# A change to a kernel

A Trainium2 kernel in Tile. Each change is traced through the code before it is run; then its result is given, and at the end why.

## The inputs

From the reference program:

~~~python
D_MODEL = 1024
BATCH = 1
SEQ = 1024
DEPTH = 1
DEC_BATCH = 8
DEC_SEQ = 16
PAST_LEN = 1024
CHUNK = 64
Q_BLOCK = 128
HG_HEADS = 4
HG_DK = 128
HG_DV = 128
MLA_HEADS = 4
MLA_NOPE = 128
MLA_ROPE = 64
MLA_V = 128
Q_LORA = 384
KV_LORA = 256
ROPE_THETA = 10000.0
MLA_SCALE = (MLA_NOPE + MLA_ROPE) ** -0.5
MIX_WIDTH = HG_HEADS * HG_DV + MLA_HEADS * MLA_V
IN_WIDTH = 2 * HG_HEADS * HG_DK + 2 * HG_HEADS * HG_DV + Q_LORA + KV_LORA + MLA_ROPE
D_FF = 2816
CONV_W = 3
EPS = 1e-6
kernel_name = 'hymba_hgrn2_mla_convglu_adaln_stream_step'
_drawn_inputs = setup_inputs
def setup_inputs(seed: int = 0) -> dict:
    key = jax.random.key(seed)
    ks = jax.random.split(key, 26)
    D = D_MODEL
    L = DEPTH
    def nrm(k, shape, scale):
        return jax.random.normal(k, shape, jnp.float32) * scale
    return {
        'x_prompt': nrm(ks[0], (BATCH, SEQ, D), 1.0),
        'x_sample': nrm(ks[1], (DEC_BATCH, DEC_SEQ, D), 1.0),
        'c_prompt': nrm(ks[2], (BATCH, D), 1.0),
        'c_sample': nrm(ks[3], (DEC_BATCH, D), 1.0),
        'cache_kv_latent': nrm(ks[4], (L, DEC_BATCH, PAST_LEN, KV_LORA), 1.0),
        'cache_k_rope': nrm(ks[5], (L, DEC_BATCH, PAST_LEN, MLA_ROPE), 1.0),
        'state_hgrn': nrm(ks[6], (L, DEC_BATCH, HG_HEADS, HG_DK, HG_DV), 0.5),
        'state_ffn_conv': nrm(ks[7], (L, DEC_BATCH, CONV_W - 1, D_FF), 1.0),
        'w_ada': nrm(ks[8], (L, D, 6 * D), 0.5 * D ** -0.5),
        'b_ada': nrm(ks[9], (L, 6 * D), 0.01),
        'norm_mix_gain': 1.0 + nrm(ks[10], (L, D), 0.02),
        'w_in': nrm(ks[11], (L, D, IN_WIDTH), D ** -0.5),
        'hg_lb_logits': nrm(ks[12], (L + 1, HG_HEADS * HG_DK), 0.1),
        'hg_norm_gain': 1.0 + nrm(ks[13], (L, HG_DV), 0.02),
        'mla_q_norm_gain': 1.0 + nrm(ks[14], (L, Q_LORA), 0.02),
        'mla_kv_norm_gain': 1.0 + nrm(ks[15], (L, KV_LORA), 0.02),
        'w_uq': nrm(ks[16], (L, Q_LORA, MLA_HEADS * (MLA_NOPE + MLA_ROPE)), Q_LORA ** -0.5),
        'w_uk': nrm(ks[17], (L, KV_LORA, MLA_HEADS, MLA_NOPE), KV_LORA ** -0.5),
        'w_uv': nrm(ks[18], (L, KV_LORA, MLA_HEADS, MLA_V), KV_LORA ** -0.5),
        'w_out': nrm(ks[19], (L, MIX_WIDTH, D), MIX_WIDTH ** -0.5),
        'norm_ffn_gain': 1.0 + nrm(ks[20], (L, D), 0.02),
        'w_up': nrm(ks[21], (L, D, 2 * D_FF), D ** -0.5),
        'conv_w': nrm(ks[22], (L, CONV_W, D_FF), CONV_W ** -0.5),
        'conv_b': nrm(ks[23], (L, D_FF), 0.01),
        'w_down': nrm(ks[24], (L, D_FF, D), D_FF ** -0.5),
        'final_norm_gain': 1.0 + nrm(ks[25], (D,), 0.02),
    }
def setup_inputs(seed=0):
    import zlib
    import numpy as np
    out = dict(_drawn_inputs(seed))
    spreads = {}
    factors = {'cache_kv_latent': 5.074,
     'cache_k_rope': 8.0,
     'norm_mix_gain': 2.996,
     'hg_norm_gain': 8.0,
     'mla_q_norm_gain': 8.0,
     'mla_kv_norm_gain': 3.011,
     'w_uq': 2.827,
     'w_uk': 3.138,
     'norm_ffn_gain': 8.876,
     'conv_b': 37.322,
     'final_norm_gain': 7.757}
    for name, (base, spread) in spreads.items():
        noise = np.random.default_rng([zlib.crc32(name.encode()), seed]).standard_normal(out[name].shape)
        drawn = base * np.exp(spread * noise) if base else spread * noise
        out[name] = __import__('jax').numpy.asarray(drawn.astype(out[name].dtype))
    for name, factor in factors.items():
        out[name] = (out[name] * factor).astype(out[name].dtype)
    return out
~~~

## The kernel

This version passes the check below. Parts that the changes do not touch are left out, as marked.

~~~python
import math
from contextlib import ExitStack
from itertools import chain
import numpy as np
import concourse.bacc as bacc
import concourse.bass as bass
import concourse.tile as tile
from concourse import mybir
from concourse.bass_utils import run_bass_kernel_spmd
F32 = mybir.dt.float32
F32R = mybir.dt.float32r
U8 = mybir.dt.uint8
# ... lines 13 to 15 left out
P = 128
DM = 1024
SEQ = 1024
NB = 8
DS = 16
NSMP = NB * DS
T = SEQ + NSMP
PAST = 1024
HH = 4
QL = 384
KVL = 256
ROPE = 64
DFF = 2816
NFF = DFF // P
EPS = 1e-6
SCALE = (128 + 64) ** -0.5
HSCALE = 128 ** -0.5
KT = DM // P
# ... lines 34 to 39 stand in the diff
SH1, SC1, G1, SH2, SC2, G2 = range(6)
ADA_BLOCKS = (
    [((SC1, i), (SH1, i)) for i in range(8)]
    + [((G1, 2 * i), (G1, 2 * i + 1)) for i in range(4)]
    + [((SC2, i), (SH2, i)) for i in range(8)]
    + [((G2, 2 * i), (G2, 2 * i + 1)) for i in range(4)]
)
V_BADA = 0
V_GMIX = 48
V_GFFN = 56
V_GFIN = 64
V_QG = 72
V_KVG = 75
V_HGG = 77
V_LB = 78
# ... lines 55 to 60 stand in the diff
    s = np.arange(P) % 32
    t = np.arange(32)
    for i, h in enumerate(LEVELS):
        if h == 0:
            ok = s[:, None] == t[None, :]
        else:
            ok = (
                (s[:, None] // (2 * h) == t[None, :] // (2 * h))
                & ((s[:, None] // h) % 2 == 0)
                & ((t[None, :] // h) % 2 == 1)
            )
        m[:, i] = ok
    return m
def _rope_tables():
    half = ROPE // 2
    inv = (10000.0 ** (-np.arange(half) / half)).astype(np.float32)
    pos = np.concatenate([np.arange(SEQ), np.tile(PAST + np.arange(DS), NB)]).astype(np.float32)
    ang = (pos[None, :] * inv[:, None]).astype(np.float32)
    cos = np.cos(ang.astype(np.float64)).astype(np.float32)
    sin = np.sin(ang.astype(np.float64)).astype(np.float32)
    return np.tile(cos, (4, 1)), np.concatenate([-sin, sin, -sin, sin], 0)
def layout(i):
# ... lines 83 to 85 left out
    x = np.concatenate([g["x_prompt"].reshape(SEQ, DM), g["x_sample"].reshape(NSMP, DM)], 0)
    r = {"x": c(x.T.reshape(KT, P, T))}
    cc = np.zeros((32, DM), f)
    cc[0] = g["c_prompt"][0]
    cc[1:9] = g["c_sample"]
    r["c"] = c(cc.T.reshape(KT, P, 32).transpose(1, 0, 2))
    wa = g["w_ada"][0].reshape(KT, P, 6, KT, P)
    r["w_ada"] = c(np.stack([
        np.concatenate([wa[:, :, m, j].transpose(1, 0, 2) for m, j in b], -1) for b in ADA_BLOCKS
    ]))
    w = g["w_in"][0]
    def unit(a):
        return a.reshape(a.shape[0] // P, P, a.shape[1]).transpose(1, 0, 2)
    def cols(a, o, n=P):
        return unit(a[:, o:o + n])
    kp = w[:, 2688:2752]
    r["w_in"] = c(np.stack(
        [cols(w, o + P * h) for h in range(HH) for o in (512, 1536, 0)]
        + [cols(w, 2048 + P * j) for j in range(5)]
        + [unit(np.concatenate([kp, kp], 1))]
    ))
    r["w_hi"] = c(np.stack([cols(w, 1024 + 256 * p, 256) for p in range(2)]))
# ... lines 108 to 116 left out
    r["lat"] = c(lat.reshape(NB, 8, P, KVL).transpose(0, 2, 1, 3))
    r["latT"] = c(lat.reshape(NB, PAST, 2, P).transpose(0, 3, 2, 1))
    r["kpeT"] = c(g["cache_k_rope"][0].transpose(0, 2, 1).reshape(NB // 2, P, PAST))
    r["st_h"] = c(g["state_hgrn"][0].transpose(1, 2, 0, 3))
    r["st_c"] = c(g["state_ffn_conv"][0].reshape(NB, 2, NFF, P).transpose(3, 2, 0, 1))
    wo = g["w_out"][0]
    r["w_out"] = c(np.stack([cols(wo, P * d) for d in range(KT)]))
    wu = g["w_up"][0]
    r["w_up"] = c(np.stack([np.stack([cols(wu, P * j), cols(wu, DFF + P * j)]) for j in range(NFF)]))
    r["w_down"] = c(g["w_down"][0].reshape(NFF, P, DM))
    def ch(a):
        return a.reshape(-1, P).T
# ... lines 129 to 137 left out
    blk = np.arange(P)[:, None] // DS
    bm = np.concatenate([blk % 4 == np.arange(4), blk % 2 == np.arange(2)], 1).astype(f)
    r["cst"] = c(np.concatenate([np.eye(P, dtype=f), np.ones((P, P), f), sel, bm], 1))
# ... lines 141 to 144 left out
OUTS = {
    "y": (KT, P, T),
    "lat_o": (2, P, T),
    "kpe_o": (ROPE, T),
    "sp_o": (HH, P, P),
    "ss_o": (HH, P, NB, P),
    "cv_o": (P, NFF, 9, 2),
}
def unlayout(o):
    y = o["y"].reshape(DM, T).T
    lat = o["lat_o"].reshape(KVL, T).T
    kpe = o["kpe_o"].T
    cv = o["cv_o"].transpose(2, 3, 1, 0).reshape(9, 2, DFF)
    c = np.ascontiguousarray
    return (
        c(y[:SEQ]).reshape(1, SEQ, DM),
        c(y[SEQ:]).reshape(NB, DS, DM),
        c(lat[:SEQ]).reshape(1, 1, SEQ, KVL),
        c(kpe[:SEQ]).reshape(1, 1, SEQ, ROPE),
        c(o["sp_o"]).reshape(1, 1, HH, P, P),
        c(cv[:1]).reshape(1, 1, 2, DFF),
        c(lat[SEQ:]).reshape(1, NB, DS, KVL),
        c(kpe[SEQ:]).reshape(1, NB, DS, ROPE),
        c(o["ss_o"].transpose(2, 0, 1, 3)).reshape(1, NB, HH, P, P),
        c(cv[1:]).reshape(1, NB, 2, DFF),
    )
class Layer:
    def __init__(self, tc, I, O, ctx):
# ... lines 173 to 183 stand in the diff
        return f"{s}{self.n}"
    def u(self, shape=(P, T), dt=F32, s="u"):
        return self.up.tile(list(shape), dt, tag="u", bufs=24, name=self.name(s))
    def b(self, shape=(P, T), dt=F32, s="b"):
        return self.up.tile(list(shape), dt, tag="b", bufs=12, name=self.name(s))
    def s(self, shape, dt=F32):
        return self.up.tile(list(shape), dt, tag="s", bufs=6, name=self.name("s"))
    def t(self, n=1, k="t"):
# ... lines 192 to 197 stand in the diff
        for _ in range(n):
            self.advance(self.bg)
        for _ in range(2):
            self.advance(self.slow)
    def advance(self, gens):
        for g in list(gens):
            if next(g, self) is self:
                gens.remove(g)
    def drain(self, gens=None):
        while gens or (gens is None and self.bg):
            self.advance(gens or self.bg)
    def wload(self, src, shape, eng=None, new=None):
        nc = self.nc
        w = new or self.w
        raw, hi, lo = w(shape), w(shape, F32R), w(shape, F32R)
        nc.sync.dma_start(raw, src)
        if eng == "both":
            with self.tc.high_priority():
                nc.scalar.copy(hi, raw)
                nc.vector.tensor_sub(lo[:, :7], raw[:, :7], hi[:, :7].bitcast(F32))
                nc.gpsimd.tensor_sub(lo[:, 7:], raw[:, 7:], hi[:, 7:].bitcast(F32))
            return hi, lo
# ... lines 220 to 227 stand in the diff
    def mm3(self, out, w, x, start, stop):
        mm = self.nc.tensor.matmul
        mm(out, lhsT=w[0], rhs=x[0], start=start, stop=False)
        mm(out, lhsT=w[0], rhs=x[1], start=False, stop=False)
        mm(out, lhsT=w[1], rhs=x[0], start=False, stop=stop)
    def rstd(self, r, v, l):
        nc = self.nc
        nc.scalar.activation(l, v, AF.Ln)
        nc.scalar.activation(r, l, AF.Exp, scale=-0.5)
        nc.vector.tensor_mul(l, r, r)
        nc.vector.scalar_tensor_tensor(l, v, -0.5, l, op0=ALU.mult, op1=ALU.mult)
        nc.vector.scalar_tensor_tensor(r, l, 1.5, r, op0=ALU.add, op1=ALU.mult)
    def ms(self, v, sq, n, tag="bg"):
        nc = self.nc
        w = sq.shape[-1]
        for o in range(0, w, 512):
            m = min(512, w - o)
            p = self.ps(tag)
            nc.tensor.matmul(p[:, :m], lhsT=self.ones, rhs=sq[:, o:o + m], start=True, stop=True)
            nc.vector.tensor_scalar(v[:, o:o + m], p[:, :m], 1.0 / n, EPS, op0=ALU.mult, op1=ALU.add)
    def explog(self):
        self.tc.keep_in_program_order(self.nc.scalar.preload_act_table_set("natural_log_exp_and_others"))
    def constants(self):
        nc, I = self.nc, self.I
        self.vec = self.const([P, NV])
        cst = self.const([P, 2 * P + 24])
        self.ident, self.ones = cst[:, :P], cst[:, P:2 * P]
        self.sel, self.of4, self.of2 = cst[:, 2 * P:2 * P + 18], cst[:, 2 * P + 18:2 * P + 22], cst[:, 2 * P + 22:]
        self.msk = self.const([P, len(LEVELS), 32], U8)
        self.mod = self.const([P, 6, KT, 9])
        self.sc = [self.const([P, KT, 32]) for _ in range(2)]
        self.explog()
# ... lines 260 to 262 left out
        nc.vector.tensor_copy(self.ones_r, one.to_broadcast([P, P]))
        self.ct = self.s([P, KT, 32])
        nc.sync.dma_start(self.ct, I["c"])
        self.xs = [self.b(s="x") for _ in range(KT)]
        for kt in range(KT):
            nc.sync.dma_start(self.xs[kt][:, :TG], I["x"][kt, :, :TG])
            if kt == 2:
                nc.sync.dma_start(cst, I["cst"])
        nc.sync.dma_start(self.vec, I["vecs"])
    def prepare(self):
        nc, I = self.nc, self.I
# ... lines 274 to 276 left out
        nc.scalar.activation(sg, self.ct[:, :, :9], AF.Exp, scale=-1.0)
# ... lines 278 to 281 left out
        V = self.vec
        nc.vector.tensor_scalar_add(V[:, V_BADA + 8 * SC1:V_BADA + 8 * SC1 + 8], V[:, V_BADA + 8 * SC1:V_BADA + 8 * SC1 + 8], 1.0)
        nc.vector.tensor_scalar_add(V[:, V_BADA + 8 * SC2:V_BADA + 8 * SC2 + 8], V[:, V_BADA + 8 * SC2:V_BADA + 8 * SC2 + 8], 1.0)
        nc.vector.tensor_scalar_mul(V[:, V_QG:V_QG + 3], V[:, V_QG:V_QG + 3], SCALE)
        a, b = V[:, V_LB:V_LB + 4], V[:, V_LB + 4:V_LB + 8]
# ... lines 287 to 301 left out
    def ada_load(self, b, new=None):
# ... lines 303 to 313 left out
    def ada_out(self, part, bs):
# ... lines 315 to 319 left out
        res = self.ps("bg")
        for j in range(2):
            nc.tensor.matmul(res[:, 9 * n * j:9 * n * (j + 1)], lhsT=sb[:, P * j:P * j + P], rhs=self.sel[:, :9 * n], start=True, stop=True)
        for q, b in enumerate(bs):
            for j, (m, i) in enumerate(ADA_BLOCKS[b]):
                bias = self.vec[:, V_BADA + 8 * m + i:V_BADA + 8 * m + i + 1]
# ... lines 326 to 334 left out
        part = self.ps("bg")
# ... lines 336 to 343 left out
                part = part or self.ps("bg")
                self.ada_mm(part, self.sc[i], w, i == 0, i == 1)
            yield from self.ada_out(part, (b, b + 1))
    def smod(self, m, i):
        return self.mod[:, m, i, 1:9].unsqueeze(2).to_broadcast([P, NB, DS])
    def modulate(self, t, kt, sc, sh, lo, hi):
        nc = self.nc
        n = min(hi, SEQ) - lo
        if n > 0:
            nc.scalar.activation(t[:, :n], t[:, :n], AF.Identity, bias=self.mod[:, sh, kt, 0:1], scale=self.mod[:, sc, kt, 0:1])
        if hi > SEQ:
            v = t[:, n:].rearrange("p (b t) -> p b t", t=DS)
            nc.vector.tensor_mul(v, v, self.smod(sc, kt))
            nc.vector.tensor_add(v, v, self.smod(sh, kt))
    def front(self):
        nc, I = self.nc, self.I
        cs = [slice(TG * g, TG * g + TG) for g in range(NTG)]
        xs = self.xs
        h = self.h = [(self.u(dt=F32R, s="hh"), self.u(dt=F32R, s="hl")) for _ in range(KT)]
        r = {}
        def load(g):
            for kt in range(KT):
                nc.sync.dma_start(xs[kt][:, cs[g]], I["x"][kt, :, cs[g]])
        def weight(src, shape, new):
            raw, hi, lo = [f(shape, t) for f, t in zip(new, (F32, F32R, F32R))]
# ... lines 369 to 375 left out
        def stats(g):
            c = cs[g]
            p = self.ps("bg")
            l = self.s([P, TG])
            for kt in range(KT):
                if g == 0:
                    sq = l if kt == KT - 1 else self.s([P, TG])
# ... lines 383 to 397 left out
        def prep(kt, g):
# ... lines 399 to 410 left out
        W, wa = [], []
# ... lines 412 to 439 left out
            banks += [self.ps("mm") for _ in range(4)] + [self.ps("bg") for _ in range(2)]
# ... lines 441 to 475 left out
        outs = [self.u(s="po") for _ in range(3)]
        vs = [self.u([P, NT, P], s="v") for _ in range(2)]
# ... lines 478 to 490 left out
            b = [self.ps("mm") for _ in range(3)]
# ... lines 492 to 504 left out
                p = self.ps("mm")
# ... lines 506 to 509 left out
    def fill(self):
        while self.queue and len(self.ahead) < 2:
            self.ahead.append(self.wload(*self.queue.pop(0)))
    def next_weight(self):
        self.fill()
        w = self.ahead.pop(0)
        self.fill()
        return w
    def unit(self, j, scale=None, steps=4, new=None):
# ... lines 519 to 533 left out
    def vpair(self, pr, steps=3):
        nc = self.nc
        ws = [self.next_weight() for _ in range(2)]
        vs = [self.u([P, NT, P], s="v") for _ in range(2)]
# ... lines 538 to 549 left out
    def hgrn(self, hd, hf, hg, hq, v):
        nc, I = self.nc, self.I
        s0 = self.b([P, NB, P], s="s0")
        nc.sync.dma_start(s0, I["st_h"][hd])
        f, gate = self.b(s="f"), self.b(s="gate")
# ... lines 555 to 569 left out
        for li, h in enumerate(LEVELS + (32,)):
# ... lines 571 to 573 left out
            else:
                X = self.b(s="X")
# ... lines 576 to 593 left out
            pb = self.ps("bg")
# ... lines 595 to 608 left out
            pv = pb[:, :32 * nt].rearrange("p (j t) -> p j t", t=32)
# ... lines 610 to 616 left out
        X = self.b([P, 8, 2, 64], s="X")
# ... lines 618 to 630 left out
        pb = self.ps("bg")
# ... lines 632 to 642 left out
            pb = self.ps("bg")
# ... lines 644 to 649 left out
            pb = self.ps("bg")
# ... lines 651 to 664 left out
        pu = [self.ps("bg") for _ in range(2)]
# ... lines 666 to 672 left out
        pb = self.ps("bg")
# ... lines 674 to 680 left out
        ot, sq = self.b(s="ot"), self.b(s="sq")
# ... lines 682 to 684 left out
            pb = self.ps("bg")
# ... lines 686 to 701 left out
            p = self.ps("bg")[:, :TG]
# ... lines 703 to 710 left out
    def phase_b(self):
        self.mix = [self.dp.tile([P, T], F32, name=self.name("mix")) for _ in range(8)]
        vs = [None] * HH
        units = [(self.I["w_in"][j], [P, KT, P]) for j in range(18)]
        pair = [(self.I["w_hi"][1, :, 4 * i:4 * i + 4], [P, 4, 256]) for i in range(2)]
        self.queue = units[3:9] + pair + units[9:18]
        self.ahead = []
        for hd in range(HH):
            if hd == 0:
                (hf, hg, hq), vs[:2] = self.front()
            else:
                hf, hg, hq = self.unit(3 * hd), self.unit(3 * hd + 1), self.unit(3 * hd + 2, HSCALE)
            if hd == 2:
                vs[2:] = self.vpair(1)
            self.drain()
# ... lines 726 to 728 left out
    def normed(self, tiles, g, n):
        nc, V = self.nc, self.vec
        acc, sq = self.b(s="acc"), self.b(s="sq")
# ... lines 732 to 801 left out
    def mla_in(self):
        nc, I, V = self.nc, self.I, self.vec
        cq = [self.unit(12 + j, steps=3) for j in range(3)]
        lat = []
        self.drain()
# ... lines 807 to 809 left out
        self.cos, self.sin = self.b(s="cos"), self.b(s="sin")
# ... lines 811 to 813 left out
        lat.append(self.unit(15, steps=2, new=self.b))
        lat.append(self.unit(16, steps=2, new=self.b))
        self.drain()
        self.bg.append(self.latent_kv(lat))
        kp = self.unit(17, steps=2)
        self.drain()
# ... lines 820 to 823 left out
        order = (4, 0, 1, 2, 3, 5)
        wq = {}
        for n, u in enumerate(order):
            if n % 2 == 0:
                pr = order[n:n + 2]
                raw, hi, lo = self.w([P, 2, 3, P]), self.w([P, 2, 3, P], F32R), self.w([P, 2, 3, P], F32R)
# ... lines 830 to 835 left out
            if n == 3:
                self.wuk, self.wuv = [], []
                for a, m in ((self.wuk, "w_uk"), (self.wuv, "w_uv")):
                    raw, hi, lo = self.w([P, 2, 512]), self.u([P, 2, 512], F32R), self.u([P, 2, 512], F32R)
# ... lines 840 to 847 left out
            else:
                new = self.u if u == 4 else self.b
                raw = new(s="qr")
# ... lines 851 to 867 left out
    def keys(self, pr):
        nc = self.nc
        K = []
# ... lines 871 to 882 left out
        V = []
# ... lines 884 to 898 left out
        for p, _ in pieces:
# ... lines 900 to 916 left out
    def scores(self, h, pj, K):
        nc, mm = self.nc, self.nc.tensor.matmul
# ... lines 919 to 921 left out
        for i in (2 * pj, 2 * pj + 1):
# ... lines 923 to 927 left out
            pieces = []
# ... lines 929 to 942 left out
    def weights_t(self, pj, Ps):
# ... lines 944 to 946 left out
        for k in range(0, nk, 2):
            pb = self.ps("bg")
            last = k == nk - 2
# ... lines 950 to 962 left out
        po = self.ps("bg")
# ... lines 964 to 975 left out
    def sample_mla(self):
        nc, I, mm = self.nc, self.I, self.nc.tensor.matmul
# ... lines 978 to 981 left out
            p = self.ps("bg")
# ... lines 983 to 987 left out
        p = self.ps("bg")
# ... lines 989 to 991 left out
        for pr in range(NB // 2):
            bs = (2 * pr, 2 * pr + 1)
# ... lines 994 to 1021 left out
            new = self.s([P, DS])
            pb = self.ps("bg")
# ... lines 1024 to 1027 left out
                ps.append(self.ps("bg"))
# ... lines 1029 to 1037 left out
            for o in range(2):
                nc.scalar.activation(pt[:, 512 * o:512 * o + 512], ps[o], AF.Exp, bias=mx[0], accum_out=ls[o])
            for j, b in enumerate(bs):
                r = slice(64 * j, 64 * j + 64)
                nc.scalar.activation(pt[r, PAST + DS * b:PAST + DS * b + DS], new[r], AF.Exp, bias=mx[0][r], accum_out=ls[2][r])
# ... lines 1043 to 1050 left out
            for o in range(0, NT, 4):
                m = min(4, NT - o)
                pb = self.ps("bg")
                for j in range(m):
                    with self.tc.high_priority():
                        nc.tensor.transpose(pb[:, P * j:P * j + P], pt[:, P * (o + j):P * (o + j) + P], self.ident)
                nc.scalar.copy(PT[:, o:o + m], pb[:, :P * m].rearrange("p (j t) -> p j t", t=P))
            yield
            po = self.ps("bg")
            for k in range(NT):
                for j in range(2):
                    rhs = ln if k == 8 else ln_[j][k // 4][:, k % 4]
                    mm(po[64 * j:64 * j + 64, :KVL], lhsT=PT[:, k, 64 * j:64 * j + 64], rhs=rhs, start=k == 0, stop=k == NT - 1, tile_position=(0, 64 * j))
# ... lines 1064 to 1066 left out
            pb = self.ps("bg")
            for c in range(2):
                nc.tensor.transpose(pb[:, P * c:P * c + P], ol[:, P * c:P * c + P], self.ident)
            for j, b in enumerate(bs):
                for c in range(2):
                    nc.scalar.copy(ql[:, c, b], pb[:, P * c + 64 * j:P * c + 64 * j + 64].rearrange("p (h t) -> p h t", t=DS))
            yield
        wv = self.u([P, 2, 512], s="wv")
        nc.sync.dma_start(wv, I["w_uv"])
        pb = self.ps("bg")
        for h in range(HH):
            for c in range(2):
                mm(pb[:, P * h:P * h + P], lhsT=wv[:, c, P * h:P * h + P], rhs=ql[:, c, :, h], start=c == 0, stop=c == 1)
        os_ = self.u([P, HH, P], s="os")
        nc.scalar.copy(os_, pb.rearrange("p (h t) -> p h t", t=P))
        for h in range(HH):
            nc.scalar.dma_start(self.mix[4 + h][:, SEQ:], os_[:, h])
        yield
    def phase_c(self):
        nc = self.nc
        self.mla_in()
        soft, turned = None, None
        for pr in range(2):
            K, V = self.keys(pr)
            if pr == 1:
                self.bg.append(self.sample_mla())
            for i in range(2):
                h = 2 * pr + i
                for pj in range(4):
                    Ps = self.scores(h, pj, K[i])
                    if turned:
                        self.values(*turned)
                    turned = soft and (soft[0], soft[1], self.weights_t(soft[1], soft[2]), soft[3])
# ... lines 1100 to 1133 stand in the diff
        if first:
            nc.scalar.activation(acc, x, AF.Square)
        else:
# ... lines 1137 to 1300 stand in the diff
        for i, a in enumerate(parts):
            nc.tensor.matmul(p, lhsT=self.ones, rhs=a, start=i == 0, stop=i == len(parts) - 1)
        nc.vector.tensor_scalar(v, p, 1.0 / DM, EPS, op0=ALU.mult, op1=ALU.add)
        yield
# ... lines 1305 to 1315 stand in the diff
def body(tc, I, O):
    with ExitStack() as ctx:
        L = Layer(tc, I, O, ctx)
        L.constants()
        L.phase_b()
        L.phase_c()
        L.phase_d()
        L.ffn()
def kernel(**inputs):
    arrays = layout(inputs)
    nc = bacc.Bacc("TRN2", target_bir_lowering=False, num_devices=1)
    I = {k: nc.dram_tensor(f"in_{k}", a.shape, mybir.dt.from_np(a.dtype), kind="ExternalInput").ap() for k, a in arrays.items()}
    O = {k: nc.dram_tensor(f"out_{k}", list(s), F32, kind="ExternalOutput").ap() for k, s in OUTS.items()}
    with tile.TileContext(nc) as tc:
        body(tc, I, O)
    r = run_bass_kernel_spmd(nc, [{f"in_{k}": a for k, a in arrays.items()}], core_ids=[0])
    return unlayout({k: r.results[0][f"out_{k}"] for k in OUTS})
~~~

## The check

Each version is built for the chip and then run in the instruction-level simulator with its race detector on. The run must end, and the outputs must be finite and agree with the reference within bounds. A version can fail by a data race, a semaphore race, a deadlock, NaN or inf, wrong values, a read of memory that it has not written, or a refusal by the build. The simulator fills memory that was never written with NaN and refuses most reads of bytes that still belong to an earlier tile. Tile gives a tile its slot at its first write; tiles of one tag take their slots in the order in which the code first writes them, while other ready work may be reordered; a deadlock over slots is found when the kernel is built.

## Change 1, to the kernel above

~~~diff
--- before.py
+++ after.py
@@ -34,6 +34,7 @@
 TG = 384
 NTG = 3
 NT = T // P
+HALF = T // 4
 EXT = 2 + SEQ + NB * (DS + 2)
 CV = EXT - 2
 NEG = -3.0e38
@@ -55,6 +56,7 @@
 V_CW = 86
 V_CB = 152
 NV = 174
+FB11, FB22, FB21, FT1, FT2, FT3, FT4 = range(7)
 LEVELS = (0, 1, 2, 4, 8, 16)
 def _masks():
     m = np.zeros((P, len(LEVELS), 32), np.float32)
@@ -173,11 +175,12 @@
         self.tc, self.nc, self.I, self.O = tc, tc.nc, I, O
         e = ctx.enter_context
         self.cp = e(tc.tile_pool(name="cp", bufs=1))
+        self.pp = e(tc.tile_pool(name="pp", bufs=1, space=bass.MemoryType.PSUM))
+        self.dp = e(tc.tile_pool(name="dp", bufs=1, space=bass.MemoryType.DRAM))
         self.wp = e(tc.tile_pool(name="wp", bufs=1))
         self.up = e(tc.tile_pool(name="up", bufs=1))
-        self.pp = e(tc.tile_pool(name="pp", bufs=1, space=bass.MemoryType.PSUM))
-        self.dp = e(tc.tile_pool(name="dp", bufs=1, space=bass.MemoryType.DRAM))
         self.n = 0
+        self.slabs = {}
         self.bg, self.slow = [], []
     def name(self, s):
         self.n += 1
@@ -192,6 +195,23 @@
         return self.up.tile([P, n], F32, tag="t", bufs=12, name=self.name(k))
     def ps(self, tag="mm"):
         return self.pp.tile([P, 512], F32, tag=tag, bufs=4, name=self.name(tag))
+    def w(self, shape, dt=F32):
+        return self.wp.tile(list(shape), dt, tag="w", bufs=7, name=self.name("w"))
+    def slab(self, kind, i, dt):
+        if (kind, i, dt) not in self.slabs:
+            n = self.name(kind)
+            if kind == "W":
+                t = self.wp.tile([P, DM], dt, tag="w", bufs=7, name=n)
+            else:
+                t = self.up.tile([P, T if kind == "U" else EXT], dt, tag=kind.lower(), bufs=24 if kind == "U" else 12, name=n)
+            self.slabs[kind, i, dt] = t
+        return self.slabs[kind, i, dt]
+    def U(self, i, n=T):
+        return self.slab("U", i, F32R)[:, :n]
+    def B(self, i, n=T, dt=F32):
+        return self.slab("B", i, dt)[:, :n]
+    def W(self, i, dt=F32R, n=DM):
+        return self.slab("W", i, dt)[:, :n]
     def const(self, shape, dt=F32):
         return self.cp.tile(list(shape), dt, name=self.name("c"))
     def step(self, n):
@@ -220,8 +240,6 @@
         nc.scalar.copy(hi, raw)
         (eng or nc.gpsimd).tensor_sub(lo, raw, hi.bitcast(F32))
         return hi, lo
-    def w(self, shape, dt=F32):
-        return self.wp.tile(list(shape), dt, tag="w", bufs=7, name=self.name("w"))
     def split(self, hi, lo, raw):
         self.nc.scalar.copy(hi, raw)
         self.nc.vector.tensor_sub(lo, raw, hi.bitcast(F32))
@@ -1100,34 +1118,9 @@
                     soft = (h, pj, Ps, V)
                     self.step(2)
         self.values(*turned)
-        self.queue = [(self.I["w_out"][d], [P, KT, P], "both") for d in range(KT)] * NTG
-        self.queue += [(self.I["w_up"][j, i], [P, KT, P], nc.vector) for j, i in ((0, 0), (1, 0), (0, 1))]
-        self.fill()
+        self.queue, self.ahead, self.n_out = list(range(KT)) * 2, [], 0
+        self.out_weights()
         self.values(soft[0], soft[1], self.weights_t(soft[1], soft[2]), soft[3])
-    def mixed(self, g, ms, new=None):
-        nc = self.nc
-        for k in range(0, KT, 3):
-            n = min(3, KT - k)
-            raw, hi, lo = (new or self.u)([P, 3, TG], s="mr"), self.u([P, 3, TG], F32R, s="mh"), self.u([P, 3, TG], F32R, s="ml")
-            for i in range(n):
-                nc.sync.dma_start(raw[:, i], self.mix[k + i][:, TG * g:TG * g + TG])
-            self.split(hi[:, :n], lo[:, :n], raw[:, :n])
-            ms += [(hi[:, i], lo[:, i]) for i in range(n)]
-            yield
-    def proj_out(self, g, ms, steps=2):
-        nc = self.nc
-        c = slice(TG * g, TG * g + TG)
-        acc = self.s([P, TG])
-        for d in range(KT):
-            nc.sync.dma_start(self.x2[d][:, c], self.I["x"][d, :, c])
-            w = self.next_weight()
-            p = self.ps()
-            for k in range(KT):
-                self.mm3(p[:, :TG], (w[0][:, k], w[1][:, k]), ms[k], k == 0, k == KT - 1)
-            self.residual(self.x2[d], p, d, c, G1)
-            self.sumsq(acc, self.x2[d][:, c], d == 0, nc.vector)
-            self.step(steps)
-        return acc
     def sumsq(self, acc, x, first, eng=None):
         nc = self.nc
         eng = eng or nc.gpsimd
@@ -1137,164 +1130,321 @@
             sq = self.s([P, TG])
             nc.scalar.activation(sq, x, AF.Square)
             eng.tensor_add(acc, acc, sq)
-    def norm2(self, g, acc):
-        nc = self.nc
-        c = slice(TG * g, TG * g + TG)
-        r, v = self.s([P, TG]), self.s([P, TG])
-        self.ms(v, acc, DM)
+    def out_weights(self):
+        nc = self.nc
+        while self.queue and len(self.ahead) < 2:
+            i = self.n_out % 2
+            self.n_out += 1
+            raw, hi, lo = [a.rearrange("p (k n) -> p k n", n=P) for a in (self.W(5 + i, F32), self.W(2 * i), self.W(2 * i + 1))]
+            nc.sync.dma_start(raw, self.I["w_out"][self.queue.pop(0)])
+            with self.tc.high_priority():
+                nc.scalar.copy(hi, raw)
+                nc.vector.tensor_sub(lo[:, :7], raw[:, :7], hi[:, :7].bitcast(F32))
+                nc.gpsimd.tensor_sub(lo[:, 7:], raw[:, 7:], hi[:, 7:].bitcast(F32))
+            self.ahead.append((hi, lo))
+    def mixed(self, hf, ms):
+        nc = self.nc
+        n = 2 * HALF
+        for k in range(0, KT, 2):
+            raw, hi, lo = self.u([P, 2, n], s="mr"), self.u([P, 2, n], F32R, s="mh"), self.u([P, 2, n], F32R, s="ml")
+            for i in range(2):
+                nc.sync.dma_start(raw[:, i], self.mix[k + i][:, n * hf:n * hf + n])
+            self.split(hi, lo, raw)
+            ms += [(hi[:, i], lo[:, i]) for i in range(2)]
+            yield
+    def x2_slab(self, hf, k):
+        return self.B(4 + k).rearrange("p (two n) -> p two n", two=2)
+    def proj_out(self, hf, ms, steps):
+        nc = self.nc
+        n = 2 * HALF
+        base = n * hf
+        st = self.B(10).rearrange("p (two n) -> p two n", two=2) if hf == 0 else self.u([P, 2, n], s="st")
+        acc, sq = st[:, 0], st[:, 1]
+        for d in range(KT):
+            x2 = self.x2_slab(hf, d % 4)[:, d // 4]
+            nc.sync.dma_start(x2, self.I["x"][d, :, base:base + n])
+            self.out_weights()
+            w = self.ahead.pop(0)
+            self.out_weights()
+            for c in (slice(0, HALF), slice(HALF, n)):
+                p = self.ps()
+                for k in range(KT):
+                    self.mm3(p[:, :HALF], (w[0][:, k], w[1][:, k]), [a[:, c] for a in ms[k]], k == 0, k == KT - 1)
+                self.residual(x2[:, c], p, d, base + c.start, G1)
+                self.step(steps)
+            nc.scalar.dma_start(self.x2d[d][:, base:base + n], x2)
+            nc.scalar.activation(sq if d else acc, x2, AF.Square)
+            if d:
+                nc.vector.tensor_add(acc, acc, sq)
+        return acc
+    def form_slabs(self, hf):
+        if hf == 0:
+            s = [self.U(i) for i in range(14)]
+        else:
+            s = [self.U(i) for i in range(14, 20)] + [self.B(i, T, F32R) for i in range(4, 8)] + [self.U(i) for i in range(20, 24)]
+        s = [a.rearrange("p (k n) -> p k n", n=HALF) for a in s]
+        order = (FB11, FB21, FB22, FT1, FT2, FT4, FT3)
+        return {f: (s[2 * i], s[2 * i + 1]) for i, f in enumerate(order)}
+    def norm2(self, hf, acc, forms):
+        nc = self.nc
+        n = 2 * HALF
+        base = n * hf
+        rv = self.B(11).rearrange("p (two n) -> p two n", two=2) if hf == 0 else self.u([P, 2, n], s="rv")
+        r, v = rv[:, 0], rv[:, 1]
+        for i in range(2):
+            c = slice(HALF * i, HALF * i + HALF)
+            p = self.ps("bg")[:, :HALF]
+            nc.tensor.matmul(p, lhsT=self.ones, rhs=acc[:, c], start=True, stop=True)
+            nc.vector.tensor_scalar(v[:, c], p, 1.0 / DM, EPS, op0=ALU.mult, op1=ALU.add)
         yield
         self.rstd(r, v, acc)
         yield
-        for d in range(KT):
+        forms.update(self.form_slabs(hf))
+        if hf == 0:
+            bs = [self.B(i).rearrange("p (k n) -> p k n", n=HALF) for i in range(4)]
+        else:
+            bs = [self.B(2).rearrange("p (k n) -> p k n", n=HALF)] + [self.u([P, 4, HALF], s="nb") for _ in range(3)]
+        b12, b11, b22, b21 = bs
+        for k in range(4):
+            x = self.x2_slab(hf, k)
+            nc.vector.tensor_mul(x, x, r.unsqueeze(1).to_broadcast([P, 2, n]))
+            for i, outs in enumerate(((b12, b11), (b22, b21))):
+                d = k + 4 * i
+                for c, o in enumerate(outs):
+                    lo = base + HALF * c
+                    m = max(0, min(HALF, SEQ - lo))
+                    nc.scalar.activation(o[:, k, :m], x[:, i, HALF * c:HALF * c + m], AF.Identity, bias=self.mod[:, SH2, d, 0:1], scale=self.mod[:, SC2, d, 0:1])
+                    if m < HALF:
+                        y, z = [a.rearrange("p (b t) -> p b t", t=DS) for a in (x[:, i, HALF * c + m:HALF * c + HALF], o[:, k, m:])]
+                        nc.vector.tensor_mul(z, y, self.smod(SC2, d))
+                        nc.vector.tensor_add(z, z, self.smod(SH2, d))
             yield
-            t = self.s([P, TG])
-            with self.tc.high_priority():
-                nc.gpsimd.tensor_mul(t, self.x2[d][:, c], r)
-            self.modulate(t, d, SC2, SH2, TG * g, TG * g + TG)
-            self.split(self.h2[d][0][:, c], self.h2[d][1][:, c], t)
+        def split(f, x):
+            self.split(*forms[f], x)
+        split(FB11, b11)
+        yield
+        split(FB21, b21)
+        yield
+        nc.vector.tensor_sub(b11, b12, b11)
+        split(FB22, b22)
+        yield
+        nc.vector.tensor_sub(b12, b22, b12)
+        nc.vector.tensor_sub(b22, b22, b11)
+        split(FT1, b11)
+        yield
+        split(FT2, b22)
+        nc.vector.tensor_sub(b21, b21, b22)
+        yield
+        split(FT4, b21)
+        yield
+        split(FT3, b12)
+        yield
+    def residual(self, x2, p, d, lo, m):
+        nc = self.nc
+        n = x2.shape[-1]
+        k = min(n, SEQ - lo)
+        nc.vector.scalar_tensor_tensor(x2[:, :k], p[:, :k], self.mod[:, m, d, 0:1], x2[:, :k], op0=ALU.mult, op1=ALU.add)
+        if k < n:
+            t = self.tmp()
+            nc.vector.tensor_mul(t.rearrange("p (b t) -> p b t", t=DS), p[:, k:n].rearrange("p (b t) -> p b t", t=DS), self.smod(m, d))
+            nc.vector.tensor_add(x2[:, k:], x2[:, k:], t)
     def phase_d(self):
-        self.x2 = [self.b(s="x2") for _ in range(KT)]
-        self.h2 = [(self.u(dt=F32R, s="h2h"), self.u(dt=F32R, s="h2l")) for _ in range(KT)]
-        ms0, ms1, ms2 = [], [], []
+        self.x2d = [self.dp.tile([P, T], F32, name=self.name("x2d")) for _ in range(KT)]
+        self.forms = {}, {}
+        ms0, ms1 = [], []
         self.drain([self.mixed(0, ms0)])
-        acc0 = self.proj_out(0, ms0)
-        self.drain([self.mixed(1, ms1)])
-        def second():
-            n = self.norm2(0, acc0)
+        self.bg = [chain(*self.bg, self.mixed(1, ms1))]
+        acc0 = self.proj_out(0, ms0, 2)
+        self.drain()
+        self.drain(self.slow) if self.slow else None
+        self.bg.append(self.norm2(0, acc0, self.forms[0]))
+        acc1 = self.proj_out(1, ms1, 1)
+        self.drain()
+        self.prep = self.prepare_up(0)
+        self.pieces = [next(self.prep) for _ in range(7)]
+        self.drain([self.norm2(1, acc1, self.forms[1])])
+    def prepare_up(self, j):
+        nc, I = self.nc, self.I
+        a, v = [self.B(i, DM).rearrange("p (k n) -> p k n", n=P) for i in (10, 11)]
+        nc.sync.dma_start(a, I["w_up"][j, 0])
+        nc.sync.dma_start(v, I["w_up"][j, 1])
+        yield
+        def form(i, x):
+            t = self.W(i).rearrange("p (two k n) -> p two k n", two=2, n=P)
+            self.split(t[:, 0], t[:, 1], x)
+            return t[:, 0], t[:, 1]
+        hi, lo = [self.W(i).rearrange("p (k n) -> p k n", n=P) for i in (0, 1)]
+        self.split(hi, lo, a)
+        yield [(hi[:, :4], lo[:, :4]), (hi[:, 4:], lo[:, 4:])]
+        s1 = self.slab("B", 9, F32)[:, T // 2:T // 2 + 512].rearrange("p (k n) -> p k n", n=P)
+        nc.vector.tensor_add(s1, v[:, :4], v[:, 4:])
+        nc.vector.tensor_sub(v[:, :4], a[:, :4], v[:, :4])
+        nc.vector.tensor_sub(a[:, :4], s1, a[:, :4])
+        yield form(2, a[:, :4])
+        yield form(3, s1)
+        yield form(4, v[:, :4])
+        yield form(5, v[:, 4:])
+        nc.vector.tensor_sub(a[:, 4:], a[:, 4:], a[:, :4])
+        yield form(6, a[:, 4:])
+    def tmp(self):
+        return self.s([P, P])
+    def ffn(self):
+        nc = self.nc
+        self.gd = [self.dp.tile([P, T], F32, name=self.name("gd")) for _ in range(NFF)]
+        sin, sout = [self.s([P, NFF, NB, 2]) for _ in range(2)]
+        tail = self.s([P, NFF, 2])
+        nc.sync.dma_start(sin, self.I["st_c"])
+        for j in range(NFF):
+            self.up_pair(j, sin, sout, tail)
+        nc.scalar.dma_start(self.O["cv_o"][:, :, :NB], sout)
+        nc.scalar.dma_start(self.O["cv_o"][:, :, NB], tail)
+        self.down()
+    def up_pair(self, j, sin, sout, tail):
+        nc, V = self.nc, self.vec
+        e = self.slab("B", (1, 3)[j % 2], F32)
+        c, v = self.slab("B", 2, F32), self.B(0)
+        nc.gpsimd.memset(e[:, :2], 0.0)
+        nc.gpsimd.tensor_copy(self.seqs(e, 2)[:, :, :2], sin[:, j])
+        (_, (a11, a12), s2, s1, s3, a22, s4) = self.pieces
+        nxt = self.prepare_up(j + 1) if j + 1 < NFF else iter(())
+        self.pieces = [next(nxt, None)]
+        X, Y, W = {}, {}, {}
+        p1, u3 = [self.slab("B", i, F32)[:, :T // 2].rearrange("p (h n) -> p h n", h=2) for i in (8, 9)]
+        u2 = self.slab("B", 8, F32)[:, T // 2:T].rearrange("p (h n) -> p h n", h=2)
+        def mult(acc, w, f, h, start, stop):
+            hi, lo = self.forms[h][f]
+            out = acc[h][:, :HALF]
+            for k in range(4):
+                for i, (l, x) in enumerate(((w[0], hi), (w[0], lo), (w[1], hi))):
+                    nc.tensor.matmul(out, lhsT=l[:, k], rhs=x[:, k], start=start and k == 0 and i == 0, stop=stop and k == 3 and i == 2, skip_group_check=True)
+        def snap(t, h):
+            nc.scalar.copy(t[:, h], X[h][:, :HALF])
+        def put_a(s, acc, h, i):
+            lo = 2 * HALF * h + HALF * i
+            hi = min(lo + HALF, SEQ)
+            nc.vector.tensor_add(e[:, 2 + lo:2 + hi], s[:, h, :hi - lo], acc[h][:, :hi - lo])
+            if hi - lo < HALF:
+                x, y = [q.rearrange("p (b t) -> p b t", t=DS) for q in (s[:, h, hi - lo:], acc[h][:, hi - lo:HALF])]
+                nc.vector.tensor_add(self.seqs(e, 2)[:, :, 2:], x, y)
+        def do_p1(h):
+            X[h] = self.ps("mm")
+            mult(X, a11, FB11, h, True, True)
+            snap(p1, h)
+        def do_p2(h):
+            Y[h] = self.ps("bg")
+            mult(Y, a12, FB21, h, True, True)
+            put_a(p1, Y, h, 1)
+        def do_p6(h):
+            mult(X, s2, FT2, h, False, True)
+            snap(u2, h)
+        def do_p5(h):
+            W[h] = self.ps("bg")
+            mult(W, s1, FT1, h, True, True)
+        def do_p7(h):
+            mult(X, s3, FT3, h, False, True)
+            snap(u3, h)
+            o = 2 * HALF * h
+            nc.vector.tensor_add(v[:, o:o + HALF], u3[:, h], W[h][:, :HALF])
+        def do_p4(h):
+            mult(X, a22, FT4, h, False, True)
+            o = 2 * HALF * h + HALF
+            nc.scalar.copy(v[:, o:o + HALF], X[h][:, :HALF])
+        def do_p3(h):
+            mult(W, s4, FB22, h, False, True)
+            put_a(u2, W, h, 0)
+        steps = (do_p1, do_p2, do_p6, do_p5, do_p7, do_p4, do_p3)
+        def more():
+            self.pieces.append(next(nxt, None))
+        if j in (0, NFF - 1):
+            for h in range(2):
+                for f in steps:
+                    f(h)
             for _ in range(5):
-                yield next(n)
-            yield from self.mixed(2, ms2, self.b)
-            yield from n
-        self.bg = [chain(*self.bg, second())]
-        acc1 = self.proj_out(1, ms1, 2)
+                more()
+        else:
+            for i, f in enumerate(steps):
+                for h in range(2):
+                    f(h)
+                if i >= 2:
+                    more()
+        nc.gpsimd.tensor_copy(sout[:, j], e[:, SEQ:SEQ + 18 * 8].rearrange("p (n c) -> p n c", c=18)[:, :, :2])
+        nc.gpsimd.tensor_copy(tail[:, j], e[:, EXT - 2:])
+        w = [V[:, V_CW + NFF * i + j:V_CW + NFF * i + j + 1] for i in range(3)]
+        nc.scalar.activation(c[:, :CV], e[:, :CV], AF.Identity, bias=V[:, V_CB + j:V_CB + j + 1], scale=w[0])
+        for i in (1, 2):
+            nc.vector.scalar_tensor_tensor(c[:, :CV], e[:, i:i + CV], w[i], c[:, :CV], op0=ALU.mult, op1=ALU.add)
+        nc.scalar.activation(c[:, :CV], c[:, :CV], AF.Gelu)
+        nc.vector.tensor_mul(v[:, :SEQ], v[:, :SEQ], c[:, :SEQ])
+        vs = v[:, SEQ:].rearrange("p (b t) -> p b t", t=DS)
+        nc.vector.tensor_mul(vs, vs, self.seqs(c, 2)[:, :, :DS])
+        nc.scalar.dma_start(self.gd[j], v)
+        more()
+    def down(self):
+        nc, I, V = self.nc, self.I, self.vec
+        LAST = 2
+        count = 0
+        def two(a):
+            return a[:, :896].rearrange("p (two n) -> p two n", two=2)
+        wraw = [self.B(10, DM), self.B(11, DM)] + [self.W(i, F32) for i in range(4)]
+        graw = [self.B(3, 896)] + [self.W(i, F32, 896) for i in (4, 5)]
+        def load(jp, c):
+            nonlocal count
+            n = c.stop - c.start
+            s = [self.U(6 * (count % 4) + i) for i in range(6)]
+            out = []
+            for i in range(2):
+                raw = wraw[(2 * count + i) % 6]
+                nc.sync.dma_start(raw, I["w_down"][2 * jp + i])
+                wh, wl = [a[:, :DM] for a in s[2 * i:2 * i + 2]]
+                self.split(wh, wl, raw)
+                out.append((wh, wl))
+            gr = two(graw[count % 3])
+            for i in range(2):
+                nc.sync.dma_start(gr[:, i, :n], self.gd[2 * jp + i][:, c])
+            gh, gl = [two(a) for a in s[4:]]
+            self.split(gh[:, :, :n], gl[:, :, :n], gr[:, :, :n])
+            count += 1
+            return [(2 * jp + i, out[i], (gh[:, i, :n], gl[:, i, :n])) for i in range(2)]
+        for ci, c in enumerate((slice(704, T), slice(256, 704), slice(0, 256))):
+            n = c.stop - c.start
+            last = c.start == 0
+            x2 = [two(self.B(((4, 5, 6, 7), (0, 1, 2, 8))[ci % 2][d // 2], 896))[:, d % 2, :n] for d in range(KT)]
+            pd = [self.ps("mm" if d < 4 else "bg") for d in range(KT)]
+            def mult(d, j, w, g):
+                self.mm3(pd[d][:, :n], [a[:, P * d:P * d + P] for a in w], g, j == 0, j == NFF - 1)
+            for jp in range(NFF // 2 - LAST):
+                for j, w, g in load(jp, c):
+                    for d in range(KT):
+                        mult(d, j, w, g)
+                self.step(1)
+            for d in range(KT):
+                nc.sync.dma_start(x2[d], self.x2d[d][:, c])
+            wg = [a for jp in range(NFF // 2 - LAST, NFF // 2) for a in load(jp, c)]
+            acc, sq = [two(self.B(9, 896))[:, i, :n] for i in range(2)]
+            for d in range(KT):
+                for j, w, g in wg:
+                    mult(d, j, w, g)
+                x = x2[d]
+                self.residual(x, pd[d], d, c.start, G2)
+                nc.scalar.activation(sq if d else acc, x, AF.Square)
+                if 0 < d < KT - last:
+                    nc.vector.tensor_add(acc, acc, sq)
+                if d in self.pool_d(c):
+                    nc.scalar.mul(x, x, V[:, V_GFIN + d:V_GFIN + d + 1])
+            if c.stop == T:
+                self.explog()
+            vr = [two(self.W(6, F32, 896))[:, i, :n] for i in range(2)]
+            self.bg.append(self.final(c, x2, [acc, sq] if last else [acc], *vr))
         self.drain()
-        self.bg.append(self.norm2(1, acc1))
-        acc2 = self.proj_out(2, ms2)
-        self.drain()
-        self.bg.append(self.norm2(2, acc2))
-    def residual(self, x2, p, d, c, m):
-        nc = self.nc
-        lo, hi = c.start, min(c.stop, SEQ)
-        nc.vector.scalar_tensor_tensor(x2[:, lo:hi], p[:, :hi - lo], self.mod[:, m, d, 0:1], x2[:, lo:hi], op0=ALU.mult, op1=ALU.add)
-        if c.stop > SEQ:
-            t = self.s([P, P])
-            nc.vector.tensor_mul(t.rearrange("p (b t) -> p b t", t=DS), p[:, hi - lo:T - lo].rearrange("p (b t) -> p b t", t=DS), self.smod(m, d))
-            nc.vector.tensor_add(x2[:, SEQ:], x2[:, SEQ:], t)
-    def ffn(self):
-        nc, I, V = self.nc, self.I, self.vec
-        sin, sout = self.s([P, NFF, NB, 2]), self.s([P, NFF, 9, 2])
-        nc.sync.dma_start(sin, I["st_c"])
-        groups = [(q, 2) for q in range(0, NFF - 4, 2)] + [(NFF - 4, 4)]
-        ext, cv, wa, wv, pv = {}, {}, {}, {}, {}
-        for q, GR in groups:
-            gs = []
-            def up_a(j, gg):
-                if j not in ext:
-                    ext[j] = self.b([P, EXT], s="ext")
-                    wa[j] = self.next_weight() if q == 0 and j < 2 else self.wload(I["w_up"][j, 0], [P, KT, P])
-                    nc.gpsimd.memset(ext[j][:, :2], 0.0)
-                    nc.gpsimd.tensor_copy(self.seqs(ext[j], 2)[:, :, :2], sin[:, j])
-                for g in gg:
-                    p = self.ps()
-                    self.gemm(p, wa[j], g)
-                    self.step(2)
-                    lo, hi = TG * g, min(TG * g + TG, SEQ)
-                    nc.scalar.copy(ext[j][:, 2 + lo:2 + hi], p[:, :hi - lo])
-                    if hi - lo < TG:
-                        nc.scalar.copy(self.seqs(ext[j], 2)[:, :, 2:], p[:, hi - lo:TG].rearrange("p (b t) -> p b t", t=DS))
-            def conv(j):
-                e = ext[j]
-                nc.gpsimd.tensor_copy(sout[:, j, :8], e[:, SEQ:SEQ + 18 * 8].rearrange("p (n c) -> p n c", c=18)[:, :, :2])
-                nc.gpsimd.tensor_copy(sout[:, j, 8], e[:, EXT - 2:])
-                c = cv[j] = self.b([P, EXT], s="cv")
-                w = [V[:, V_CW + NFF * i + j:V_CW + NFF * i + j + 1] for i in range(3)]
-                nc.vector.tensor_scalar(c[:, :CV], e[:, :CV], w[0], V[:, V_CB + j:V_CB + j + 1], op0=ALU.mult, op1=ALU.add)
-                for i in (1, 2):
-                    nc.vector.scalar_tensor_tensor(c[:, :CV], e[:, i:i + CV], w[i], c[:, :CV], op0=ALU.mult, op1=ALU.add)
-                nc.scalar.activation(c[:, :CV], c[:, :CV], AF.Gelu)
-            def up_v(j, gg):
-                if j not in wv:
-                    wv[j] = self.next_weight() if j == 0 else self.wload(I["w_up"][j, 1], [P, KT, P])
-                for g in gg:
-                    pv[j, g] = self.ps()
-                    self.gemm(pv[j, g], wv[j], g)
-            def gate(j):
-                t = self.b(s="g")
-                c = cv[j]
-                for g in range(NTG):
-                    p = pv[j, g]
-                    lo, hi = TG * g, min(TG * g + TG, SEQ)
-                    nc.vector.tensor_mul(t[:, lo:hi], c[:, lo:hi], p[:, :hi - lo])
-                    if hi - lo < TG:
-                        nc.vector.tensor_mul(
-                            t[:, SEQ:].rearrange("p (b t) -> p b t", t=DS),
-                            self.seqs(c, 2)[:, :, :DS], p[:, hi - lo:TG].rearrange("p (b t) -> p b t", t=DS))
-                gh, gl = self.u(dt=F32R, s="gh"), self.u(dt=F32R, s="gl")
-                self.split(gh, gl, t)
-                gs.append((gh, gl))
-            js = range(q, q + GR)
-            if q == 0:
-                for j in js:
-                    up_a(j, (0, 1))
-                up_v(0, (0, 1))
-                self.drain()
-                for j in js:
-                    up_a(j, (2,))
-                    conv(j)
-                up_v(0, (2,))
-                gate(0)
-                up_v(1, (0, 1, 2))
-                gate(1)
-            else:
-                for j in js:
-                    if j > q:
-                        up_a(j, (0, 1, 2))
-                    conv(j)
-                    up_v(j, (0, 1, 2))
-                    gate(j)
-            end = q + GR == NFF
-            if not end:
-                up_a(q + GR, (0, 1, 2))
-            ws = [self.wload(I["w_down"][j], [P, DM], nc.vector if end else None, self.u if j > q + 1 else None) for j in js]
-            cols = [slice(704, T), slice(256, 704), slice(0, 256)] if end else [slice(TG * g, TG * g + TG) for g in range(NTG)]
-            order = [(d, c) for c in cols for d in range(KT)] if end else [(d, c) for d in range(KT) for c in cols]
-            for d, c in order:
-                n = c.stop - c.start
-                p = self.ps("bg")
-                for i in range(GR):
-                    self.mm3(p[:, :n], [a[:, P * d:P * d + P] for a in ws[i]], [a[:, c] for a in gs[i]], i == 0, i == GR - 1)
-                self.residual(self.x2[d], p, d, c, G2)
-                if end:
-                    last = c.start == 0
-                    x = self.x2[d][:, c]
-                    if d == 0:
-                        acc, sq = self.u([P, n]), self.u([P, n])
-                    nc.scalar.activation(sq if d else acc, x, AF.Square)
-                    if 0 < d < KT - last:
-                        nc.vector.tensor_add(acc, acc, sq)
-                    if d in self.pool_d(c):
-                        nc.scalar.mul(x, x, V[:, V_GFIN + d:V_GFIN + d + 1])
-                    if d == KT - 1:
-                        if c.stop == T:
-                            self.explog()
-                        self.bg.append(self.final(c, [acc, sq] if last else [acc]))
-                    else:
-                        self.step(1)
-        self.drain()
-        nc.scalar.dma_start(self.O["cv_o"], sout)
     def seqs(self, a, o):
         return a[:, SEQ + o:SEQ + o + NB * (DS + 2)].rearrange("p (b t) -> p b t", t=DS + 2)
-    def gemm(self, p, w, g):
-        c = slice(TG * g, TG * g + TG)
-        for k in range(KT):
-            self.mm3(p[:, :TG], (w[0][:, k], w[1][:, k]), [a[:, c] for a in self.h2[k]], k == 0, k == KT - 1)
     def pool_d(self, c):
         return (1, 2, 4) if c.start == 0 else () if c.stop == T else (1, 2, 3, 5, 6, 7)
-    def final(self, c, parts):
+    def final(self, c, x2, parts, v, r):
         nc = self.nc
         last = c.start == 0
         n = c.stop - c.start
-        v, r, l = self.u([P, n]), self.u([P, n]), parts[0]
+        l = parts[0]
         if not last:
             yield
         p = self.ps()[:, :n]
@@ -1305,11 +1455,11 @@
         self.rstd(r, v, l)
         yield
         for d in range(KT):
-            y = self.u([P, n], s="y")
+            y = x2[d]
             if d in self.pool_d(c):
-                nc.gpsimd.tensor_mul(y, self.x2[d][:, c], r)
+                nc.gpsimd.tensor_mul(y, x2[d], r)
             else:
-                nc.vector.scalar_tensor_tensor(y, self.x2[d][:, c], self.vec[:, V_GFIN + d:V_GFIN + d + 1], r, op0=ALU.mult, op1=ALU.mult)
+                nc.vector.scalar_tensor_tensor(y, x2[d], self.vec[:, V_GFIN + d:V_GFIN + d + 1], r, op0=ALU.mult, op1=ALU.mult)
             (nc.scalar if last and d % 2 else nc.sync).dma_start(self.O["y"][d, :, c], y)
             if d % 2:
                 yield
~~~

### Trace

1. Hunks in order.
 - Constants: `HALF = T // 4` = 288 and seven form names.
 - `__init__`: pool order changed, `self.slabs = {}` added.
 - `w` moved; `slab`, `U`, `B`, `W` added: tiles of tags `u` (24 bufs), `b` (12) and `w` (7), cached under `(kind, i, dt)`.
 - End of `phase_c`: `out_weights` replaces the `w_out` queue. It uses `W(5+i, F32)`, `W(2*i)`, `W(2*i+1)`.
 - `mixed`, `x2_slab`, `proj_out`, `form_slabs`, `norm2`, `residual`: two column halves of 576, `x2` spilled to DRAM `x2d`, and forms in U and B slabs.
 - `phase_d`, `prepare_up`, `ffn`, `up_pair`: seven-product scheme for the up projection, W slabs 0 to 6, B slabs 0 to 3 and 8 to 11, PSUM tags `mm` and `bg`.
 - `down`, `final`: separate down projection from DRAM `gd`, with U, B and W slabs as staging.

2. Geometry. T = 1152, EXT = 2 + 1024 + 144 = 1170, CV = 1168. `x2_slab` views 1152 columns as 2 x 576. `s1` occupies B(9) columns 576 to 1087 of 1170, and `u3` occupies 0 to 575: disjoint. `two(a)` needs 896 columns and W has 1024. `seqs(c, 2)[:, :, :DS]` ends at 1026 + 7*18 + 16 = 1168 = CV, so the unwritten last columns of `c` are not read. This closes.

3. Is the seven-product algebra right? In `norm2`, c = 0 goes to `b12`/`b22` and c = 1 to `b11`/`b21`, so block column 1 is the later 288 columns. `nc.vector.tensor_sub(b11, b12, b11)` gives T1, `b12 = b22 - b12` gives T3, `b22 = b22 - T1` gives T2, and `b21 = b21 - T2` gives minus the usual T4, which is why P4 is added. In `prepare_up`, S1 = v halves summed, S3 = a11 - a21, S2 = S1 - a11, S4 = a12 - S2. X holds P1, then P1+P6, then +P7, then +P4. W holds P5, then +P3. The outputs are c11 = P1+P2, c12 = u2+W, c22 = u3+P5, c21 = X after P4. All agree, and `put_a` and the writes to `v` place them in the matching columns. This closes.

4. PSUM. Per pair, X takes two `mm` banks, Y and W two `bg` banks each, out of four apiece. Each accumulator has its own tile, so no second `start=True` falls in a bank with an open group; the Trainium skill's PSUM page warns only of two groups in one bank and quadrant. `down` opens 4 + 4 tiles, and `residual` empties each before the next group's tile takes its bank; `final` takes an `mm` bank, and where the next group's four already hold the tag it waits until `residual` has read one of them. This closes.

5. Now the slots of tag `w`. The cache is `if (kind, i, dt) not in self.slabs:`, so the same index with two dtypes is two different tiles, and the same key always returns the same tile, however late it is asked for. A tile keeps its slot from its first write until its release, which depends on all of its accessors. Which tiles are live when?
 - `out_weights`, trip 0 (i = 0): raw `W(5, F32)`, hi `W(0)`, lo `W(1)`, both F32R.
 - Trip 1 (i = 1): raw `W(6, F32)`, hi `W(2)`, lo `W(3)`.
 - Later trips, to the sixteenth, reuse these six tiles.
 Six of seven slots are held.

6. Can those six be released before the next new W tile? `prepare_up(0)` uses `W(0)`, `W(1)` as F32R (cached), then `form(2, ...)`, `form(3, s1)` on cached `W(2)`, `W(3)`. `form(4, v[:, :4])` makes the new tile `W(4, F32R)`: the seventh slot. `form(5, v[:, 4:])` makes `W(5, F32R)`, an eighth tile, and `form(6, ...)` a ninth, `W(6, F32R)`.
 The F32R tiles 0 to 4 are written again by every `prepare_up(j)` to j = 21 and read by `up_pair(21)`, so none is released before the end of the up projection. Do `W(5, F32)` and `W(6, F32)` end with `out_weights`? In `down`, `graw = [self.B(3, 896)] + [self.W(i, F32, 896) for i in (4, 5)]` asks for key ("W", 5, F32), already in `self.slabs`: the same tile. `nc.sync.dma_start(gr[:, i, :n], ...)` writes it there. `vr = [two(self.W(6, F32, 896))...` does the same for `W(6, F32)`. Both are therefore held until `down`.

7. Follow the wait. The first write of `W(5, F32R)` (the `nc.scalar.copy` in `split`) needs a slot of tag `w`. Every one of the seven belongs to a tile with accesses still to come: five within the up loop, whose products read `a22` from `W(5, F32R)` itself in `do_p4`, and two in `down`. `down` reads `self.gd`, which `up_pair` writes from `v`, and `v` depends on the a22 product. So the slots' release waits on instructions that wait for the write that has no slot. Reordering of ready work does not help, since the loads into `gr` depend on `gd`, and even the raw writes of a live tile do not release it. This is a cycle.

8. Could earlier `w` tiles from the previous phases have any bearing? They only hold slots for longer; they do not add any. Could the F32 and F32R tiles share bytes? Nothing printed ties them: each `slab` miss calls `self.wp.tile(..., tag="w", bufs=7)` separately, and no bitcast is used.

9. The same test on tag `b`. By `norm2(1)`, F32 slabs 0 to 3 are live (1 to 3 used by `up_pair` and `down`, 0 by `v`), as are 4 to 7 (`x2_slab`, and again in `down`: `(4, 5, 6, 7)` with `self.B(..., 896)`), 9 (`s1`), 10 and 11 (`prepare_up`). That is 11. `form_slabs(1)` adds `self.B(i, T, F32R) for i in range(4, 8)`, four tiles, and `up_pair` adds B(8, F32). 16 tiles contend for 12 slots, and the F32 4 to 7 are released only after `down`. The same cycle stands independently here.

10. Tag `u`: U slabs exist only as F32R, indices 0 to 23, so `U(6 * (count % 4) + i)` in `down` hits existing tiles. In `norm2(1)`, 14 slabs plus `st`, `rv`, three `nb` are 19; FB11 and FB21 make 23, and by FB22 `st`, `rv` have been read for the last time. This tag closes.

11. Weighing. Arithmetic, geometry and PSUM hold. The slot counts do not: tag `w` needs a ninth tile with seven slots, and tag `b` a sixteenth with twelve, because the dtype is part of the slab's key while the F32 tiles are used again in `down`. The `w` cycle is met first in the code, at `form(5, ...)` of `prepare_up(0)`, and on every schedule. Forecast: the build finds a deadlock over slots before anything runs.

Verdict before the run: it deadlocks (chance of passing: 6 in 100).

### Result

The version deadlocked.

~~~text
DeadlockException: Deadlock detected!
Tile W1160_8127 (needed by I-8128, InstTensorCopy from kernel.py::244) is waiting for a slot of tag 'w' of pool 'wp' (bufs=7); all of that tag's slots are held by W1159_8124, W986_6696, W987_6697, W988_6698, W989_6703, W990_6704, W991_6705.
Tile B1172_8153 (needed by I-8209, InstTensorTensor from kernel.py::245) is waiting for a slot of tag 'b' of pool 'up' (bufs=12); all of that tag's slots are held by B1022_6805, B1023_6806, B1046_6929, B1056_7034, B1079_7158, B1114_7580, B1134_7668, B1135_7669, B1136_7670, B1137_7671, B1158_8116, B1171_8152.
Tile U1176_8157 (needed by I-8214, InstTensorTensor from kernel.py::245) is waiting for a slot of tag 'u' of pool 'up' (bufs=24); all of that tag's slots are held by U1120_7654, U1121_7655, U1122_7656, U1123_7657, U1124_7658, U1125_7659, U1126_7660, U1127_7661, U1128_7662, U1129_7663, U1130_7664, U1131_7665, U1132_7666, U1133_7667, U1165_8146, U1166_8147, U1167_8148, U1168_8149, U1169_8150, U1170_8151, U1175_8156, nb1179_8160, nb1180_8161, nb1181_8162.
If the tiles on a line above must be live at the same time, raise bufs= for their tag or give some of them another tag.
  line 1479, in kernel: with tile.TileContext(nc) as tc:
~~~

## Trying a fix

Steps 6, 7 and 9 found it: W1160 is `W(5, F32R)`, against seven 'w' holders; B1172 is `B(5, T, F32R)`, against twelve; U1176 merely follows. The slabs of `out_weights` and `x2_slab` need their own lifetimes, also because both get overwritten before earlier contents are read.

~~~diff
--- before.py
+++ after.py
@@ -1119,5 +1119,5 @@
                     self.step(2)
         self.values(*turned)
-        self.queue, self.ahead, self.n_out = list(range(KT)) * 2, [], 0
+        self.queue, self.ahead = list(range(KT)) * 2, []
         self.out_weights()
         self.values(soft[0], soft[1], self.weights_t(soft[1], soft[2]), soft[3])
@@ -1134,7 +1134,5 @@
         nc = self.nc
         while self.queue and len(self.ahead) < 2:
-            i = self.n_out % 2
-            self.n_out += 1
-            raw, hi, lo = [a.rearrange("p (k n) -> p k n", n=P) for a in (self.W(5 + i, F32), self.W(2 * i), self.W(2 * i + 1))]
+            raw, hi, lo = self.w([P, KT, P]), self.w([P, KT, P], F32R), self.w([P, KT, P], F32R)
             nc.sync.dma_start(raw, self.I["w_out"][self.queue.pop(0)])
             with self.tc.high_priority():
@@ -1154,5 +1152,5 @@
             yield
     def x2_slab(self, hf, k):
-        return self.B(4 + k).rearrange("p (two n) -> p two n", two=2)
+        return self.B((hf, k)).rearrange("p (two n) -> p two n", two=2)
     def proj_out(self, hf, ms, steps):
         nc = self.nc
~~~

Fresh weight tiles peak at seven: popped pair, waiting pair, new raw and pair. W slabs are then F32R until `up_pair(21)` and F32 in `down`. With x2 tiles per half, tag `b` peaks at exactly twelve when `norm2(0)` first writes slabs 0 to 3, and again in the up loop; tag `u` stays within 24. Both early overwrites vanish. The remaining risk is another long-lived tile in left-out lines, or a numerical fault behind the deadlock. Chance of passing: 77 in 100.

The patched version passed the check.

The run confirms that fresh tiles for the out weights and four slabs per x2 half end the deadlock and give right values; neither part was tested alone, and the patched version was not run on a chip. It cures the fault and adds no ordering beyond the waits for slots and the order in which tiles of one tag take them. It gives up only the fixed slabs for those tiles. `slab` still keys on dtype, so any later request for an old key would need the same count.

## Why change 1 failed

A tile holds its slot until its last access in the code, and a cache that returns the old tile for an old key postpones that access; the message bears this out. Before the change, each call of `w`, `u` or `b` made a fresh tile, so each one's release came with its own last reader. That also kept a later load from writing over contents whose readers stood further down.

On a chip. The build stops while the instructions are being ordered, so no program exists and nothing reaches a chip.

The trace in hindsight. The forecast was right. Steps 5 to 7 decided it, and the message shows their count for tag `w`. Step 9 also holds: 11 + 4 + 1 = 16 for 12 slots, and the message stops at the thirteenth. The patched version has neither cycle.

Step 11 is wrong that "Arithmetic, geometry and PSUM hold" leaves only the slot counts: two overwrites, read from the code, stand behind the deadlock and would give wrong values. With two weights ahead, the second `self.out_weights()` in `proj_out` writes the next weight into the cached `W(2*i)` and `W(2*i+1)` of the weight just popped, before its matmuls are issued. The fresh `self.w(...)` tiles remove this.

`proj_out(1, ...)` also loads x2 into the first half of `B(4)` to `B(6)` before `norm2(0, ...)` has read it there. The key `(hf, k)` in `x2_slab` removes this, since each half then has its own tiles. No run showed either overwrite, as the build stopped first.

Step 10, "This tag closes", is true only of the tag taken alone, and its count stops before FT4. With fourteen slabs of the first half, six of the second, U1175 and three `nb` tiles, 24 are held, and U1176 waits. That is a consequence of `b`: the blocked FT1 and FT2 splits keep `nb` tiles live, and without that block their release would free the slots that the last U slabs need.

To carry over. When tiles are cached under a key and share one tag, list every key's first write and last access across the whole kernel. Count the keys live together, and any fresh tiles of the tag, against `bufs`, since a late access through an old key keeps its slot through everything between. Then check that each new content is written only after the last reader of the old one in the code.
